# A change to a kernel

A Trainium2 kernel in Tile. Each change is traced through the code before it is run; then its result is given, and at the end why.

## The reference

~~~python
import numpy as np
def setup_inputs():
    m, k, n = 2048, 2048, 2048
    return {
        "a": np.random.randn(m, k).astype(np.float32),
        "b": np.random.randn(k, n).astype(np.float32),
        "gamma": np.random.randn(n).astype(np.float32),
        "eps": np.float32(1e-5),
    }
def reference(a: np.ndarray, b: np.ndarray, gamma: np.ndarray, eps: np.float32) -> np.ndarray:
    x = np.matmul(a, b)
    rms = np.sqrt(np.mean(x ** 2, axis=-1, keepdims=True) + eps)
    return (gamma * x / rms).astype(np.float32)
import numpy as _np_drawn
_drawn = setup_inputs
def setup_inputs():
    _np_drawn.random.seed(86419146)
    return _drawn()
~~~

## The kernel

This version passes the check below.

~~~python
from contextlib import ExitStack
import concourse.bass as bass
import concourse.tile as tile
from concourse import bass_utils, mybir
from concourse._compat import with_exitstack
from concourse.masks import make_identity
FP32 = mybir.dt.float32
BF16 = mybir.dt.bfloat16
FP16 = mybir.dt.float16
I32 = mybir.dt.int32
ACTF = mybir.ActivationFunctionType
ALU = mybir.AluOpType
@with_exitstack
def kernel_body(
    ctx: ExitStack,
    tc: tile.TileContext,
    a: bass.AP,
    b: bass.AP,
    gamma: bass.AP,
    eps: float,
    out: bass.AP,
):
    nc = tc.nc
    P = 128
    M, K = a.shape
    _, N = b.shape
    KT = K // P
    KP = KT // 2
    W2 = 2 * P
    MB = M // P
    CH = 512
    NCH = N // CH
    HALF = N // 2
    HB = 4
    NG = MB // 2
    G0 = HB // 2
    PAIR = G0 - 1
    G2 = G0 + 2
    KQ = KP // 2
    ctx.enter_context(tc.manual_schedule())
    consts = ctx.enter_context(tc.tile_pool(name="consts", bufs=1))
    a_pool = ctx.enter_context(tc.tile_pool(name="a_pool", bufs=2))
    sq_pool = ctx.enter_context(tc.tile_pool(name="sq_pool", bufs=1))
    stat_pool = ctx.enter_context(tc.tile_pool(name="stat_pool", bufs=4))
    msq_pool = ctx.enter_context(tc.tile_pool(name="msq_pool", bufs=8))
    psum = ctx.enter_context(tc.tile_pool(name="psum", bufs=1, space=bass.MemoryType.PSUM))
    inv_sqrt_n = 1.0 / float(N) ** 0.5
    tbank = psum.tile([P, CH], FP32, name="tbank")
    acc = [psum.tile([P, CH], FP32, name=f"acc_{n}") for n in range(7)]
    early = consts.tile([P, 6 * 2048], BF16, name="early")
    head_at = consts.tile([P, KT, HB, P], BF16, name="head_at")
    head_flat = head_at.rearrange("p t r m -> p (t r m)")
    raw = [[consts.tile([P, 2, HALF], BF16, name=f"b_{j}_{kp}") for kp in range(KP)]
           for j in range(2)]
    t_left = consts.tile([P, 3, KP, CH], BF16, name="t_left")
    t_right = early.rearrange("p (s k n) -> p s k n", s=3, k=KP)
    sums = [t_left, t_right]
    a0f = early[:, 0:2048].bitcast(FP32).rearrange("p (r k) -> p r k", r=HB)
    NAH = 6
    ah_slot = [early[:, 6144 + s * 1024:6144 + (s + 1) * 1024].rearrange("p (r k) -> p r k", r=HB)
               for s in range(NAH)]
    at_even = consts.tile([P, 2, KT, P], FP16, name="at_even")
    at_odd = head_flat.bitcast(FP16)[:, 0:2 * K].rearrange("p (b t m) -> p b t m", b=2, t=KT)
    x_slot = [consts.tile([P, HALF], FP32, name=f"x_{n}") for n in range(8)]
    gamma_sb = consts.tile([P, N], FP32, name="gamma_sb")
    a16_first = consts.tile([P, K], FP16, name="a16_first")
    a16_slot = {HB: x_slot[2 * HB - 1].bitcast(FP16), HB + 1: a16_first}
    t_two = {2: a16_first.bitcast(BF16), 3: head_flat[:, 2 * K:3 * K], 4: head_flat[:, 3 * K:4 * K]}
    t_two = {s: t.rearrange("p (k n) -> p k n", k=KQ) for s, t in t_two.items()}
    y_two = x_slot[5].bitcast(FP16).rearrange("p (s k m) -> p s k m", s=4, k=KQ)
    a16_half = consts.tile([P, HALF], FP16, name="a16_half")
    s_sum = {s: consts.tile([P, KP, P], FP16, name=f"s_{s}") for s in (2, 3, 4)}
    def at(mb):
        return (at_even, at_odd)[(mb // 2) % 2][:, mb % 2]
    def copy_on(engine):
        return nc.scalar.copy if engine == "A" else nc.vector.tensor_copy
    def add(out, in0, in1, op=ALU.add):
        nc.vector.tensor_tensor(out=out, in0=in0, in1=in1, op=op)
    for h, queue in enumerate((nc.sync, nc.scalar)):
        queue.dma_start(out=a0f[:, 2 * h:2 * h + 2, :],
                        in_=a[2 * h * P:(2 * h + 2) * P, 0:W2].rearrange("(r p) k -> p r k", p=P))
    def ah(kp):
        return ah_slot[(kp - 1) % NAH]
    def load_b(j, kp):
        for t in range(2):
            lo = kp * W2 + t * P
            nc.gpsimd.dma_start(out=raw[j][kp][:, t, :],
                                in_=b[lo:lo + P, j * HALF:(j + 1) * HALF])
    def load_head(kp):
        nc.gpsimd.dma_start(
            out=ah(kp),
            in_=a[0:HB * P, kp * W2:(kp + 1) * W2].rearrange("(r p) k -> p r k", p=P))
        load_b(0, kp)
    a32 = {}
    def load_half(mb, h):
        if h == 0:
            a32[mb] = a_pool.tile([P, K], FP32, name="a32")
        nc.gpsimd.dma_start(out=a32[mb][:, h * HALF:(h + 1) * HALF],
                            in_=a[mb * P:(mb + 1) * P, h * HALF:(h + 1) * HALF])
    def load_block(mb):
        if mb == HB + 4:
            a32[mb] = head_flat[:, 2 * K:].bitcast(FP32)
        else:
            a32[mb] = a_pool.tile([P, K], FP32, name="a32")
        nc.gpsimd.dma_start(out=a32[mb], in_=a[mb * P:(mb + 1) * P, :])
    def load_gamma(j):
        half = slice(j * HALF, (j + 1) * HALF)
        nc.gpsimd.dma_start(out=gamma_sb[:, half], in_=gamma[half].partition_broadcast(P))
    pace = consts.tile([P, 1], FP32, name="pace")
    def wait_for(src):
        nc.gpsimd.tensor_copy(out=pace, in_=src)
    load_b(0, 0)
    identity_f = t_left[:, 2, KP - 1, 0:2 * P].bitcast(FP32)
    make_identity(nc, identity_f)
    for kp in range(1, 4):
        load_head(kp)
    warm = sq_pool.tile([P, 2 * CH], BF16, name="sq")
    nc.vector.memset(warm, 0.0)
    nc.vector.memset(pace, 1.0)
    nc.scalar.activation(out=pace, in_=pace, func=ACTF.Sqrt)
    identity = consts.tile([P, P], BF16, name="identity")
    nc.vector.tensor_copy(out=identity, in_=identity_f)
    identity_h = consts.tile([P, P], FP16, name="identity_h")
    nc.vector.tensor_copy(out=identity_h, in_=identity_f)
    def busy(times):
        for _ in range(times):
            nc.tensor.matmul(acc[0], warm[:, 0:P], warm[:, 0:CH], start=True, stop=True)
    busy(8)
    def transpose_first():
        bank = [tbank, acc[6]]
        view = [b.rearrange("p (r m) -> p r m", r=HB) for b in bank]
        for t in range(2):
            for r in range(HB):
                nc.tensor.matmul(view[t][:, r, :], a0f[:, r, t * P:(t + 1) * P], identity_f,
                                 is_transpose=True, start=(r == 0), stop=(r == HB - 1))
        for t, copy in enumerate((nc.vector.tensor_copy, nc.scalar.copy)):
            for h in range(2):
                copy(out=head_at[:, t, 2 * h:2 * h + 2, :], in_=view[t][:, 2 * h:2 * h + 2, :])
    def transpose_head(kp):
        view = tbank.bitcast(BF16).rearrange("p (t r m) -> p t r m", t=2, r=HB)
        for t in range(2):
            for r in range(HB):
                nc.tensor.matmul(
                    view[:, t, r, :], ah(kp)[:, r, t * P:(t + 1) * P], identity,
                    is_transpose=True,
                    start=(t == 0 and r == 0), stop=(t == 1 and r == HB - 1),
                )
        nc.vector.tensor_copy(out=head_at[:, 2 * kp:2 * kp + 2, :, :], in_=view)
    a16 = {}
    def transpose_half(mb, h, bank):
        view = bank.bitcast(FP16).rearrange("p (g m) -> p g m", m=P)
        for n in range(8):
            kt = h * 8 + n
            nc.tensor.matmul(
                view[:, n, :], a16[mb][:, kt * P:(kt + 1) * P], identity_h,
                is_transpose=True, start=(n == 0), stop=(n == 7),
            )
        return view
    def take_transposed(mb, h, view, copy):
        copy(out=at(mb)[:, h * 8:(h + 1) * 8, :], in_=view)
    msq = {}
    n_sq = {}
    def new_msq(mb):
        msq[mb] = msq_pool.tile([P, NCH + 1], FP32, name="msq")
        n_sq[mb] = 1
    for mb in range(HB):
        new_msq(mb)
        nc.gpsimd.memset(msq[mb][:, 0:1], float(eps))
    norm = {}
    factor = {}
    def row_norm(mb):
        n2 = stat_pool.tile([P, 2], FP32, name="n2")
        for h in range(2):
            junk = sq_pool.tile([P, 2 * CH], BF16, name="sq")
            nc.scalar.activation(out=junk, in_=a32[mb][:, h * HALF:(h + 1) * HALF],
                                 func=ACTF.Square, scale=2.0 ** -8, accum_out=n2[:, h:h + 1])
        norm[mb] = stat_pool.tile([P, 1], FP32, name="norm")
        nc.scalar.activation(out=norm[mb], in_=n2[:, 0:1], func=ACTF.Sqrt, bias=n2[:, 1:2],
                             scale=1.0)
    def row_factor(mb):
        s = stat_pool.tile([P, 1], FP32, name="s")
        nc.vector.tensor_scalar_max(out=s, in0=norm.pop(mb), scalar1=1e-18)
        nc.vector.reciprocal(out=s, in_=s)
        nc.vector.tensor_single_scalar(out=s.bitcast(I32), in_=s.bitcast(I32),
                                       scalar=0x7F800000, op=ALU.bitwise_and)
        new_msq(mb)
        nc.vector.tensor_scalar(out=msq[mb][:, 0:1], in0=s, scalar1=s, scalar2=float(eps),
                                op0=ALU.mult, op1=ALU.mult)
        factor[mb] = s
    def row_apply(mb):
        a16[mb] = a16_slot[mb]
        nc.vector.tensor_scalar_mul(out=a16[mb], in0=a32.pop(mb), scalar1=factor.pop(mb))
    def prepare(mb):
        row_factor(mb)
        src, f = a32.pop(mb), factor.pop(mb)
        for h, dst in enumerate((a16_half, src.bitcast(FP16)[:, 0:HALF])):
            nc.vector.tensor_scalar_mul(out=dst, in0=src[:, h * HALF:(h + 1) * HALF], scalar1=f)
            nc.sync.dma_start_transpose(at(mb)[:, h * KP:(h + 1) * KP, :], dst)
    x_half = {}
    slot_of = {(r, h): r + HB * h for r in range(HB) for h in range(2)}
    for n, slots in enumerate(((0, 4, 1, 5), (2, 6, 3, 7), (0, 4, 1, 6), (7, 3, 2, 4),
                               (6, 1, 0, 3), (4, 2, 7, 1))):
        for m, slot in enumerate(slots):
            slot_of[HB + 2 * n + m % 2, m // 2] = slot
    def x_tile(mb, h):
        if (mb, h) not in x_half:
            x_half[mb, h] = x_slot[slot_of[mb, h]]
        return x_half[mb, h]
    def x_chunk(mb, c):
        return x_tile(mb, c // 2)[:, (c % 2) * CH:(c % 2 + 1) * CH]
    def square_of(mb, src):
        c = n_sq[mb]
        n_sq[mb] += 1
        sq = sq_pool.tile([P, 2 * CH], BF16, name="sq")
        nc.scalar.activation(out=sq[:, 0:src.shape[-1]], in_=src, func=ACTF.Square,
                             scale=inv_sqrt_n, accum_out=msq[mb][:, c:c + 1])
    def square_half(mb, h):
        square_of(mb, x_tile(mb, h))
    pre_of = {}
    rms_of = {}
    def take_pre(mb):
        pre_of[mb] = stat_pool.tile([P, 1], FP32, name="pre")
        add(pre_of[mb], msq[mb][:, 0:1], msq[mb][:, 1:2])
    def root(last, part):
        rms = stat_pool.tile([P, 1], FP32, name="rms")
        nc.scalar.activation(out=rms, in_=last, func=ACTF.Sqrt, bias=part, scale=1.0)
        return rms
    def inverse(rms):
        r = stat_pool.tile([P, 1], FP32, name="r")
        nc.vector.reciprocal(out=r, in_=rms)
        return r
    def square_right(mb):
        square_half(mb, 1)
        rms_of[mb] = root(msq[mb][:, 2:3], pre_of.pop(mb))
    def rows(mb, lo, hi):
        return out[mb * P:(mb + 1) * P, lo:hi]
    inverse_of = {}
    def finish(mb, order=(0, 1)):
        if mb not in inverse_of:
            inverse_of[mb] = inverse(rms_of.pop(mb))
        for h in order:
            x = x_half.pop((mb, h))
            nc.vector.scalar_tensor_tensor(
                out=x, in0=x, scalar=inverse_of[mb], in1=gamma_sb[:, h * HALF:(h + 1) * HALF],
                op0=ALU.mult, op1=ALU.mult)
            nc.sync.dma_start(out=rows(mb, h * HALF, (h + 1) * HALF), in_=x)
    def quarter(g, r, c):
        if g < G0:
            return head_at[:, c::2, 2 * g + r, :]
        return at(2 * g + r)[:, c::2, :]
    def sum_of(g, s):
        if s == 1:
            return quarter(g, 1, 0)
        return s_sum[s].bitcast(BF16) if g < G0 else s_sum[s]
    def a_sums(g, which, chained=True):
        a11, a12, a21, a22 = (quarter(g, r, c) for r in range(2) for c in range(2))
        terms = {3: (a22, sum_of(g, 2), ALU.subtract) if chained else (a11, a21, ALU.subtract),
                 1: (a21, a22, ALU.add),
                 2: (sum_of(g, 1), a11, ALU.subtract), 4: (a12, sum_of(g, 2), ALU.subtract)}
        for s in which:
            x, y, op = terms[s]
            nc.vector.tensor_tensor(out=sum_of(g, s), in0=x, in1=y, op=op)
    def b_quarter(j, kp, r, c):
        return raw[j][kp][:, r, c * CH:(c + 1) * CH]
    def b_diff(j, kp):
        add(sums[j][:, 1, kp, :], b_quarter(j, kp, 1, 1), b_quarter(j, kp, 0, 1), ALU.subtract)
    def b_rest(j, kp):
        b11, t1, b21, b22 = (b_quarter(j, kp, r, c) for r in range(2) for c in range(2))
        t2, t4 = sums[j][:, 0, kp, :], sums[j][:, 2, kp, :]
        add(t1, t1, b11, ALU.subtract)
        add(t2, b22, t1, ALU.subtract)
        add(t4, b21, t2, ALU.subtract)
    def product_matmul(g, j, m, bank, kp, start):
        lhsT = {1: lambda: quarter(g, 0, 0), 2: lambda: quarter(g, 0, 1),
                3: lambda: sum_of(g, 4), 4: lambda: quarter(g, 1, 1), 5: lambda: sum_of(g, 1),
                6: lambda: sum_of(g, 2), 7: lambda: sum_of(g, 3)}[m]()
        rhs = {1: lambda: b_quarter(j, kp, 0, 0), 2: lambda: b_quarter(j, kp, 1, 0),
               3: lambda: b_quarter(j, kp, 1, 1), 4: lambda: sums[j][:, 2, kp, :],
               5: lambda: b_quarter(j, kp, 0, 1), 6: lambda: sums[j][:, 0, kp, :],
               7: lambda: sums[j][:, 1, kp, :]}[m]()
        nc.tensor.matmul(bank, lhsT[:, kp, :], rhs, start=(start and kp == 0),
                         stop=(kp == KP - 1), skip_group_check=not start)
    def product(g, j, m, bank, start=True):
        for kp in range(KP):
            product_matmul(g, j, m, bank, kp, start)
    def z_two(h, j, k):
        return b_quarter(j, h * KQ + k, 1, 0)
    def b_two(s):
        for k in range(KQ):
            z11, z12, z21, z22 = (z_two(h, j, k) for h in range(2) for j in range(2))
            out, x, y = {1: (z12, z12, z11), 2: (t_two[2][:, k, :], z22, z12),
                         3: (t_two[3][:, k, :], z22, z12),
                         4: (t_two[4][:, k, :], z21, t_two[2][:, k, :])}[s]
            add(out, x, y, ALU.subtract)
    def a_two(g, r, h):
        return at(2 * (g + r))[:, 1::2, :][:, h * KQ:(h + 1) * KQ, :]
    def a_two_sums(g):
        a11, a12, a21, a22 = (a_two(g, r, h) for r in range(2) for h in range(2))
        y1, y2, y3, y4 = (y_two[:, n] for n in range(4))
        add(y3, a11, a21, ALU.subtract)
        add(y1, a21, a22)
        add(y2, y1, a11, ALU.subtract)
        add(y4, a12, y2, ALU.subtract)
    def step(g, m, bank):
        for k in range(KQ):
            lhsT = {1: lambda: a_two(g, 0, 0), 2: lambda: a_two(g, 0, 1),
                    3: lambda: y_two[:, 3], 4: lambda: a_two(g, 1, 1), 5: lambda: y_two[:, 0],
                    6: lambda: y_two[:, 1], 7: lambda: y_two[:, 2]}[m]()
            rhs = {1: lambda: z_two(0, 0, k), 2: lambda: z_two(1, 0, k), 3: lambda: z_two(1, 1, k),
                   4: lambda: t_two[4][:, k, :], 5: lambda: z_two(0, 1, k),
                   6: lambda: t_two[2][:, k, :], 7: lambda: t_two[3][:, k, :]}[m]()
            nc.tensor.matmul(bank, lhsT[:, k, :], rhs, start=(m in (1, 7) and k == 0),
                             stop=(k == KQ - 1), skip_group_check=m not in (1, 7))
    def head_rhs(c, kt):
        return raw[c // 2][kt // 2][:, kt % 2, (c % 2) * CH:(c % 2 + 1) * CH]
    def head_matmul(bank, r, c, kt):
        nc.tensor.matmul(bank, head_at[:, kt, r, :], head_rhs(c, kt),
                         start=(kt == 0), stop=(kt == KT - 1))
    later = [("b", kp) for kp in range(KP)] + [("a", n) for n in range(4)]
    def load_later(n):
        for _ in range(min(n, len(later))):
            kind, which = later.pop(0)
            load_b(1, which) if kind == "b" else load_half(HB + which // 2, which % 2)
    groups1 = [(r, c) for r in range(HB) for c in range(2)][:-1]
    last1 = (HB - 1, 1)
    banks = dict(zip(groups1, acc))
    def stream(kp, before, when):
        order = [(g, kt) for kt in (2 * kp, 2 * kp + 1) for g in groups1]
        if kp == KP - 1:
            def place(x):
                n, t = groups1.index(x[0]), x[1] % 2
                return (0, t, n) if n < 3 else (1, n, t)
            order.sort(key=place)
        for n, (g, kt) in enumerate(order):
            if n == when:
                for work in before:
                    work()
            head_matmul(banks[g], *g, kt)
    def stream_in_parts(g, kp):
        for t in range(2):
            nc.tensor.matmul(tbank, head_at[:, 2 * kp + t, g[0], :],
                             head_rhs(g[1], 2 * kp + t), start=(t == 0), stop=(t == 1))
        x = x_chunk(*g)
        if kp == 0:
            nc.scalar.copy(out=x, in_=tbank)
        else:
            add(x, tbank, x)
    def evict(groups, engines):
        for g, engine in zip(groups, engines):
            copy_on(engine)(out=x_chunk(*g), in_=banks[g])
    transpose_first()
    busy(4)
    for kp in range(KP):
        if kp + 4 < KP:
            load_head(kp + 4)
        else:
            load_later(1)
        before = [lambda: transpose_head(kp + 1)] if kp + 1 < KP else []
        if kp == KP - 2:
            before.append(lambda: a_sums(PAIR, (3,), False))
        stream(kp, before, len(groups1) + {0: 5, 1: 3}.get(kp, 2))
        if kp == KP - 1:
            evict(groups1, "ADADADA")
        stream_in_parts(last1, kp)
        if kp > 0:
            b_diff(0, kp - 1)
        if 0 < kp < KP - 2:
            b_rest(0, kp - 1)
    load_later(2)
    plain = [(r, c) for r in range(2) for c in (2, 3)]
    banks = dict(zip(plain, acc))
    u2, u4, p7 = acc[4:7]
    def stream_right(kp):
        first, second = ([(g, 2 * kp + t) for g in plain] for t in range(2))
        if kp == 0:
            for both in zip(first, second):
                for g, kt in both:
                    head_matmul(banks[g], *g, kt)
            product_matmul(PAIR, 1, 1, u2, kp, True)
            product_matmul(PAIR, 1, 2, u4, kp, True)
            return
        product_matmul(PAIR, 1, 1, u2, kp, True)
        for g, kt in first:
            head_matmul(banks[g], *g, kt)
        if kp == KP - 1:
            product_matmul(PAIR, 1, 7, p7, kp - 1, True)
        product_matmul(PAIR, 1, 2, u4, kp, True)
        if kp < KP - 1:
            product_matmul(PAIR, 1, 7, p7, kp - 1, True)
        for g, kt in second:
            head_matmul(banks[g], *g, kt)
    for kp in range(KP):
        load_later(1)
        b_diff(1, kp)
        stream_right(kp)
        if kp % 2 == 0:
            square_half(kp // 2, 0)
        if kp > 0:
            b_rest(1, kp - 1)
        if kp == 0:
            b_diff(0, KP - 1)
            b_rest(0, KP - 3)
        if kp == 1:
            b_rest(0, KP - 2)
            b_rest(0, KP - 1)
        if kp in (2, 3, 4):
            a_sums(PAIR, ((1,), (2,), (4,))[kp - 2])
    for j in (1, 0):
        load_gamma(j)
    load_block(HB + 2)
    r2, r3 = HB - 2, HB - 1
    x11, x12, x21, x22 = (x_chunk(r, c) for r in (r2, r3) for c in (2, 3))
    copy_on("A")(out=x11, in_=u2)
    product_matmul(PAIR, 1, 7, p7, KP - 1, True)
    b_rest(1, KP - 1)
    add(x11, u4, x11)
    evict(plain[:1], "A")
    row_norm(HB)
    row_norm(HB + 1)
    product(PAIR, 1, 6, u2, start=False)
    nc.vector.tensor_copy(out=u4, in_=u2)
    row_factor(HB)
    row_apply(HB)
    evict(plain[1:2], "D")
    row_factor(HB + 1)
    row_apply(HB + 1)
    evict(plain[2:3], "A")
    product(PAIR, 1, 3, acc[0])
    product(PAIR, 1, 5, u4, start=False)
    turned = [transpose_half(HB, h, (tbank, acc[1])[h]) for h in range(2)]
    take_transposed(HB, 0, turned[0], nc.scalar.copy)
    take_transposed(HB, 1, turned[1], nc.vector.tensor_copy)
    load_block(HB + 3)
    for r in range(HB):
        take_pre(r)
    square_right(0)
    evict(plain[3:], "A")
    square_right(1)
    def turn(h):
        view = transpose_half(HB + 1, h, (tbank, acc[2])[h])
        take_transposed(HB + 1, h, view, nc.vector.tensor_copy)
    for kp in range(KP):
        if kp == 6:
            turn(0)
        product_matmul(PAIR, 1, 4, u2, kp, False)
    turn(1)
    load_block(HB + 4)
    a_sums(G0, (3, 1, 2), False)
    def pair_ends():
        nc.scalar.copy(out=x22, in_=p7)
        nc.scalar.copy(out=x12, in_=u4)
        add(x21, u2, x22)
        add(x22, x12, x22)
        add(x12, acc[0], x12)
    halves = [(g, j) for g in range(G0, NG) for j in range(2)]
    B1, B2, B3, B7 = (acc[1], acc[0]), acc[3:5], (acc[6], acc[5]), acc[2]
    def chunks(n):
        g, j = halves[n]
        return [x_chunk(2 * g + r, 2 * j + c) for r in range(2) for c in range(2)]
    def do(n, m, copies=True):
        if n >= len(halves) or n < 0:
            return
        g, j = halves[n]
        b1, b2, b3 = B1[n % 2], B2[n % 2], B3[n % 2]
        if g >= G2:
            b1 = b2
        product(g, j, m, {1: b1, 2: b1, 3: b3, 4: b2, 5: b3, 6: b2, 7: B7}[m],
                start=m in (1, 7))
        if m == 1 and g >= G2:
            nc.scalar.copy(out=chunks(n)[0], in_=b2)
        elif m == 1:
            nc.scalar.copy(out=b2, in_=b1)
        elif m == 6:
            nc.scalar.copy(out=b3, in_=b2)
        elif m == 7 and copies:
            nc.scalar.copy(out=chunks(n)[2], in_=B7)
    def take(n, what, engine="A"):
        x11, x12, x21, x22 = chunks(n)
        if what == 11:
            copy_on(engine)(out=x11, in_=B1[n % 2])
        elif what == 12:
            copy_on(engine)(out=x12, in_=B3[n % 2])
        elif what == 22:
            add(x22, B3[n % 2], x21)
        else:
            add(x21, B2[n % 2], x21)
    def load_after(src, mb):
        wait_for(src)
        load_block(mb)
    def first_segment():
        n, g, j = 0, G0, 0
        nxt = 2 * g + 2
        do(n, 1)
        do(n, 7, False)
        finish(0, (1,))
        pair_ends()
        do(n, 2)
        row_norm(nxt)
        a_sums(g, (4,))
        finish(0, (0,))
        do(n, 6)
        do(n + 1, 1)
        prepare(nxt)
        do(n, 5)
        nc.scalar.copy(out=chunks(n)[2], in_=B7)
        take(n, 22)
        row_norm(nxt + 1)
        take(n, 11)
        finish(1)
        do(n, 4)
        take(n, 21)
        prepare(nxt + 1)
        square_half(2 * g + 1, j)
    X2, W2, Y2 = tbank, B1[1], B1[0]
    def first_sums(n):
        return [chunks(m)[0] for m in (n - 2, n - 1, n, n + 1)]
    def segment(n):
        g, j = halves[n]
        ra, rb, nxt = 2 * g, 2 * g + 1, 2 * g + 2
        more = g + 1 < NG
        if g >= G2 and (g - G2) % 2 == 1 and j == 0:
            block_segment(n)
            return
        first = g >= G2 and (g - G2) % 2 == 0
        do(n, 6)
        own = nxt + (g == NG - 2)
        if j == 0:
            finish(ra - 1)
            row_norm(own)
        elif g == G0:
            square_right(r2)
        do(n - 1, 3)
        take(n - 1, 12)
        if j == 0:
            square_right(ra - 2)
            prepare(own)
            a_sums(g, (4,))
            finish(ra - 2, (0, 1) if g < NG - 2 else (0,))
        else:
            if not first:
                square_half(ra, 0)
            if g == G0:
                square_right(r3)
                finish(r2, (1, 0))
            elif g == G0 + 1:
                finish(r3, (1,))
            elif g == G2:
                b_two(4)
            elif not first and g > G2:
                finish(ra - 2)
        if g < G2:
            do(n, 2)
            take(n, 11)
        if g == G2 - 1 and j == 1:
            b_two(3)
            b_two(1)
        do(n + 1, 1)
        if j == 1 and g + 2 < NG:
            wait_for(at(nxt + 1)[:, KT - 1, 0:1])
            if G0 < g < NG - 3:
                load_block(nxt + 2)
                wait_for(a32[nxt + 2][:, 0:1])
            load_block(nxt + 3)
        if j == 1:
            if first:
                a_two_sums(g)
            a_sums(g + 1, (1, 2))
        do(n, 7)
        if j == 0 and g < NG - 2:
            row_norm(nxt + 1)
        if j == 1:
            a_sums(g + 1, (3,))
            if g == NG - 3:
                row_norm(nxt + 2)
        do(n, 5)
        take(n, 22)
        if j == 0 and g == NG - 2:
            finish(ra - 2, (1,))
        if j == 1:
            take_pre(rb)
            if not first:
                take_pre(ra)
        do(n, 4)
        take(n, 21)
        if j == 0:
            square_half(rb, 0)
            if g < NG - 2:
                prepare(nxt + 1)
            if g == G2:
                b_two(2)
        else:
            if g == NG - 3:
                prepare(nxt + 2)
            if not first:
                square_right(rb)
            if g == G0:
                finish(r3, (0,))
    def block_segment(n):
        g, j = halves[n]
        ra, rb, nxt = 2 * g, 2 * g + 1, 2 * g + 2
        x00, x01, x10, x11 = first_sums(n)
        do(n, 6)
        step(g - 1, 1, X2)
        nc.scalar.copy(out=W2, in_=X2)
        row_norm(nxt)
        do(n - 1, 3)
        step(g - 1, 2, W2)
        step(g - 1, 6, X2)
        nc.scalar.copy(out=Y2, in_=X2)
        square_right(ra - 1)
        add(x00, W2, x00)
        prepare(nxt)
        load_after(at(nxt)[:, KT - 1, 0:1], nxt + 2)
        do(n + 1, 1)
        take(n - 1, 12)
        square_half(ra - 2, 0)
        finish(ra - 1)
        step(g - 1, 5, Y2)
        step(g - 1, 7, W2)
        step(g - 1, 4, X2)
        add(x11, Y2, x11)
        row_norm(nxt + 1)
        add(x10, W2, x10)
        add(x11, W2, x11)
        take_pre(ra - 2)
        do(n, 7)
        add(x10, X2, x10)
        a_sums(g, (4,))
        prepare(nxt + 1)
        step(g - 1, 3, Y2)
        do(n, 5)
        take(n, 22)
        add(x01, Y2, x01)
        square_right(ra - 2)
        do(n, 4)
        take(n, 21)
        square_half(rb, 0)
    def last_group():
        n = len(halves) - 2
        g = NG - 1
        ra, rb = 2 * g, 2 * g + 1
        x11, x12, x21, x22 = zip(chunks(n), chunks(n + 1))
        xa, xb = x_tile(ra, 0), x_tile(rb, 0)
        gam = [gamma_sb[:, c * CH:(c + 1) * CH] for c in range(NCH)]
        gam_left = gamma_sb[:, 0:HALF]
        def scaled_gamma(x, src, r, gamma_of_x):
            nc.vector.scalar_tensor_tensor(out=x, in0=src, scalar=r, in1=gamma_of_x,
                                           op0=ALU.mult, op1=ALU.mult)
        def by_r(x, r):
            nc.scalar.activation(out=x, in_=x, func=ACTF.Copy, scale=r)
        def by_r_pool(x, r):
            nc.gpsimd.tensor_scalar(out=x, in0=x, scalar1=r, scalar2=1.0,
                                    op0=ALU.mult, op1=ALU.mult)
        b2, b3 = [B2[(n + j) % 2] for j in range(2)], [B3[(n + j) % 2] for j in range(2)]
        x00, x01 = first_sums(n)[0:2]
        do(n, 6)
        step(g - 1, 1, X2)
        nc.scalar.copy(out=W2, in_=X2)
        square_right(rb - 2)
        do(n - 1, 3)
        step(g - 1, 2, W2)
        step(g - 1, 6, X2)
        nc.scalar.copy(out=Y2, in_=X2)
        finish(rb - 2)
        take(n - 1, 12)
        add(x00, W2, x00)
        do(n + 1, 1)
        step(g - 1, 5, Y2)
        step(g - 1, 7, W2)
        step(g - 1, 4, X2)
        square_half(ra - 2, 0)
        add(x11[1], Y2, x11[1])
        a_sums(g, (4,))
        add(x11[0], W2, x11[0])
        add(x11[1], W2, x11[1])
        take_pre(ra - 2)
        square_of(ra, x11[1])
        do(n, 5)
        nc.scalar.copy(out=x22[0], in_=b3[0])
        add(x11[0], X2, x11[0])
        step(g - 1, 3, Y2)
        add(x01, Y2, x01)
        square_right(ra - 2)
        do(n + 1, 6)
        finish(ra - 2)
        do(n, 7)
        add(x22[0], x21[0], x22[0])
        add(b2[0], b2[0], x21[0])
        add(x11[1], x11[1], gam[2], ALU.mult)
        do(n + 1, 5)
        nc.scalar.copy(out=x22[1], in_=b3[1])
        square_of(rb, x22[0])
        wide = a_pool.tile([P, K], FP32, name="a32")
        chunk = [wide[:, c * CH:(c + 1) * CH] for c in range(NCH)]
        add(chunk[1], x22[0], gam[1], ALU.mult)
        pre_b = stat_pool.tile([P, 1], FP32, name="part")
        add(pre_b, msq[rb][:, 0:1], msq[rb][:, 1:2])
        do(n, 3)
        take(n, 12)
        square_half(ra, 0)
        pre_a = stat_pool.tile([P, 1], FP32, name="pre")
        nc.vector.tensor_scalar(out=pre_a, in0=msq[ra][:, 0:1], scalar1=msq[ra][:, 1:2],
                                scalar2=msq[ra][:, 2:3], op0=ALU.add, op1=ALU.add)
        add(xa, xa, gam_left, ALU.mult)
        do(n + 1, 3)
        take(n + 1, 12)
        square_of(ra, x12[1])
        rms_a = root(msq[ra][:, 3:4], pre_a)
        r_a = inverse(rms_a)
        other = X2
        product(g, 1, 7, other)
        nc.scalar.copy(out=x21[1], in_=other)
        left, mid = xa[:, 0:CH], xa[:, CH:]
        by_r(left, r_a)
        nc.sync.dma_start(out=rows(ra, 0, CH), in_=left)
        by_r_pool(mid, r_a)
        nc.sync.dma_start(out=rows(ra, CH, HALF), in_=mid)
        by_r_pool(x11[1], r_a)
        add(b2[1], b2[1], x21[1])
        add(x22[1], x21[1], x22[1])
        scaled_gamma(x12[1], x12[1], r_a, gam[3])
        nc.sync.dma_start(out=rows(ra, HALF, N), in_=x_tile(ra, 1))
        do(n, 4)
        square_of(rb, b2[0])
        square_of(rb, x22[1])
        add(xb[:, 0:CH], b2[0], gam[0], ALU.mult)
        part = stat_pool.tile([P, 1], FP32, name="part")
        nc.vector.tensor_scalar(out=part, in0=pre_b, scalar1=msq[rb][:, 2:3],
                                scalar2=msq[rb][:, 3:4], op0=ALU.add, op1=ALU.add)
        add(chunk[3], x22[1], gam[3], ALU.mult)
        do(n + 1, 4)
        last_sq = stat_pool.tile([P, 1], FP32, name="last_sq")
        sq = sq_pool.tile([P, 2 * CH], BF16, name="sq")
        nc.scalar.activation(out=sq[:, 0:CH], in_=b2[1], func=ACTF.Square, scale=inv_sqrt_n,
                             accum_out=last_sq)
        r_b = inverse(root(last_sq, part))
        nc.vector.tensor_scalar_mul(out=xb[:, 0:CH], in0=xb[:, 0:CH], scalar1=r_b)
        nc.sync.dma_start(out=rows(rb, 0, CH), in_=xb[:, 0:CH])
        by_r(wide.rearrange("p (c n) -> p c n", n=CH)[:, 1::2, :], r_b)
        scaled_gamma(chunk[2], b2[1], r_b, gam[2])
        nc.sync.dma_start(out=rows(rb, CH, N), in_=wide[:, CH:])
    first_segment()
    for n in range(1, len(halves) - 2):
        segment(n)
    last_group()
_INS = ['a', 'b', 'gamma', 'eps']
_OUTS = [((2048, 2048), 'float32')]
_NUMBERS = {'eps': 9.999999747378752e-06}
def kernel(**inputs):
    import numpy as _np
    import concourse.bacc as _bacc
    import concourse.tile as _tile
    from concourse import mybir as _mybir
    from concourse.bass_utils import run_bass_kernel_spmd as _run
    nc = _bacc.Bacc("TRN2", target_bir_lowering=False, num_devices=1)
    arrays, args = {}, []
    for name in _INS:
        if name in _NUMBERS:
            args.append(_NUMBERS[name])
            continue
        a = _np.ascontiguousarray(inputs[name])
        if a.dtype.kind in "iu":
            a = a.astype(_np.int64)
        arrays[f"in_{name}_dram"] = a
        args.append(nc.dram_tensor(f"in_{name}_dram", a.shape, _mybir.dt.from_np(a.dtype), kind="ExternalInput").ap())
    for i, (shape, dtype) in enumerate(_OUTS):
        dt = _mybir.dt.from_np(_np.dtype(dtype))
        args.append(nc.dram_tensor(f"out_{i}_dram", shape, dt, kind="ExternalOutput").ap())
    with _tile.TileContext(nc) as tc:
        kernel_body(tc, *args)
    r = _run(nc, [arrays], core_ids=[0])
    got = tuple(r.results[0][f"out_{i}_dram"] for i in range(len(_OUTS)))
    return got[0]
~~~

## The check

Each version is built for the chip and then run in the instruction-level simulator with its race detector on. The run must end, and the outputs must be finite and agree with the reference within bounds. A version can fail by a data race, a semaphore race, a deadlock, NaN or inf, wrong values, a read of memory that it has not written, or a refusal by the build. The simulator fills memory that was never written with NaN and refuses most reads of bytes that still belong to an earlier tile. Tile gives a tile its slot at its first write; tiles of one tag take their slots in the order in which the code first writes them, while other ready work may be reordered; a deadlock over slots is found when the kernel is built. The race detector takes semaphore waits and drains, with what follows from them, as order. Queue order serves between TensorE's matmuls and transposes, except in the row-tile case below; on another engine it does not order a compute instruction's write after an earlier compute instruction's read, whatever the distance. It also counts as data races, when nothing orders them, two engines on one PSUM bank and 32-partition quadrant, reads included; two matmuls from different row tiles of one tiling mode into one bank and quadrant; and two Pool instructions in which different Q7 cores both read or both write the same 16 partitions, the cores being counted from each operand's start partition. A wait on an engine's compute instruction covers its earlier compute instructions. Most reads of SBUF or PSUM bytes last written under another tensor's name are refused, padding included.

## Change 1, to the kernel above

~~~diff
--- before.py
+++ after.py
@@ -68,8 +68,10 @@
     t_two = {2: a16_first.bitcast(BF16), 3: head_flat[:, 2 * K:3 * K], 4: head_flat[:, 3 * K:4 * K]}
     t_two = {s: t.rearrange("p (k n) -> p k n", k=KQ) for s, t in t_two.items()}
     y_two = x_slot[5].bitcast(FP16).rearrange("p (s k m) -> p s k m", s=4, k=KQ)
+    x_last = t_left[:, 1, 0:KQ, :].rearrange("p k n -> p (k n)").bitcast(FP32)
     a16_half = consts.tile([P, HALF], FP16, name="a16_half")
     s_sum = {s: consts.tile([P, KP, P], FP16, name=f"s_{s}") for s in (2, 3, 4)}
+    s3_last = a16_half.rearrange("p (k m) -> p k m", k=KP)
     def at(mb):
         return (at_even, at_odd)[(mb // 2) % 2][:, mb % 2]
     def copy_on(engine):
@@ -204,7 +206,8 @@
             slot_of[HB + 2 * n + m % 2, m // 2] = slot
     def x_tile(mb, h):
         if (mb, h) not in x_half:
-            x_half[mb, h] = x_slot[slot_of[mb, h]]
+            last = (mb, h) == (MB - 1, 1)
+            x_half[mb, h] = x_last if last else x_slot[slot_of[mb, h]]
         return x_half[mb, h]
     def x_chunk(mb, c):
         return x_tile(mb, c // 2)[:, (c % 2) * CH:(c % 2 + 1) * CH]
@@ -251,6 +254,8 @@
     def sum_of(g, s):
         if s == 1:
             return quarter(g, 1, 0)
+        if s == 3 and g == NG - 1:
+            return s3_last
         return s_sum[s].bitcast(BF16) if g < G0 else s_sum[s]
     def a_sums(g, which, chained=True):
         a11, a12, a21, a22 = (quarter(g, r, c) for r in range(2) for c in range(2))
@@ -310,6 +315,39 @@
                    4: lambda: t_two[4][:, k, :], 5: lambda: z_two(0, 1, k),
                    6: lambda: t_two[2][:, k, :], 7: lambda: t_two[3][:, k, :]}[m]()
             nc.tensor.matmul(bank, lhsT[:, k, :], rhs, start=(m in (1, 7) and k == 0),
+                             stop=(k == KQ - 1), skip_group_check=m not in (1, 7))
+    def z_seven(h, j):
+        return sums[j][:, 1, h * KQ:(h + 1) * KQ, :]
+    t_seven = {}
+    y_seven = []
+    def room_seven():
+        first = a_pool.tile([P, K], FP32, name="a32").bitcast(BF16)
+        last = a_pool.tile([P, K], FP32, name="a32")
+        for s, t in ((3, first[:, 0:K]), (2, first[:, K:]), (4, last.bitcast(BF16)[:, 0:K])):
+            t_seven[s] = t.rearrange("p (k n) -> p k n", k=KQ)
+        y = last.bitcast(FP16)[:, K:].rearrange("p (s k m) -> p s k m", s=4, k=KQ)
+        y_seven.extend(y[:, n] for n in range(4))
+    def b_seven(s):
+        z11, z12, z21, z22 = (z_seven(h, j) for h in range(2) for j in range(2))
+        out, x, y = {1: (z12, z12, z11), 2: (t_seven[2], z22, z12), 3: (t_seven[3], z22, z12),
+                     4: (t_seven[4], z21, t_seven[2])}[s]
+        add(out, x, y, ALU.subtract)
+    def a_seven(r, h):
+        return sum_of(NG - 2 + r, 3)[:, h * KQ:(h + 1) * KQ, :]
+    def a_seven_sums():
+        a11, a12, a21, a22 = (a_seven(r, h) for r in range(2) for h in range(2))
+        y1, y2, y3, y4 = y_seven
+        add(y1, a21, a22)
+        add(y2, y1, a11, ALU.subtract)
+        add(y3, a11, a21, ALU.subtract)
+        add(y4, a12, y2, ALU.subtract)
+    def step_seven(m, bank):
+        lhsT = {1: a_seven(0, 0), 2: a_seven(0, 1), 3: y_seven[3], 4: a_seven(1, 1),
+                5: y_seven[0], 6: y_seven[1], 7: y_seven[2]}[m]
+        rhs = {1: z_seven(0, 0), 2: z_seven(1, 0), 3: z_seven(1, 1), 4: t_seven[4],
+               5: z_seven(0, 1), 6: t_seven[2], 7: t_seven[3]}[m]
+        for k in range(KQ):
+            nc.tensor.matmul(bank, lhsT[:, k, :], rhs[:, k, :], start=(m in (1, 7) and k == 0),
                              stop=(k == KQ - 1), skip_group_check=m not in (1, 7))
     def head_rhs(c, kt):
         return raw[c // 2][kt // 2][:, kt % 2, (c % 2) * CH:(c % 2 + 1) * CH]
@@ -635,6 +673,48 @@
         do(n, 4)
         take(n, 21)
         square_half(rb, 0)
+    def put(n, what):
+        x11, x12, x21, x22 = chunks(n)
+        if what == 22:
+            nc.scalar.copy(out=x22, in_=B3[n % 2])
+        else:
+            nc.scalar.copy(out=x21, in_=B2[n % 2])
+    def group_without_seven():
+        n = len(halves) - 4
+        g = NG - 2
+        ra, rb, last = 2 * g, 2 * g + 1, 2 * g + 3
+        do(n, 6)
+        finish(ra - 1)
+        row_norm(last)
+        do(n - 1, 3)
+        take(n - 1, 12)
+        a_sums(g, (4,))
+        prepare(last)
+        do(n + 1, 1)
+        square_right(ra - 2)
+        finish(ra - 2, (1,))
+        room_seven()
+        b_seven(3)
+        b_seven(1)
+        b_seven(2)
+        do(n, 5)
+        put(n, 22)
+        do(n, 4)
+        put(n, 21)
+        do(n + 1, 6)
+        do(n, 3)
+        take(n, 12)
+        do(n + 2, 1)
+        a_sums(g + 1, (1, 2))
+        b_seven(4)
+        a_sums(g + 1, (3,))
+        a_seven_sums()
+        do(n + 1, 5)
+        put(n + 1, 22)
+        finish(ra - 2, (0,))
+        a_two_sums(g)
+        do(n + 1, 4)
+        put(n + 1, 21)
     def last_group():
         n = len(halves) - 2
         g = NG - 1
@@ -653,39 +733,59 @@
                                     op0=ALU.mult, op1=ALU.mult)
         b2, b3 = [B2[(n + j) % 2] for j in range(2)], [B3[(n + j) % 2] for j in range(2)]
         x00, x01 = first_sums(n)[0:2]
+        before = [chunks(n - 2), chunks(n - 1)]
+        step_seven(1, B7)
+        nc.scalar.copy(out=W2, in_=B7)
         do(n, 6)
+        step_seven(6, B7)
+        nc.scalar.copy(out=Y2, in_=B7)
+        step_seven(2, W2)
+        for c in (2, 3):
+            add(before[0][c], W2, before[0][c])
+        step_seven(5, Y2)
+        nc.scalar.copy(out=x21[1], in_=Y2)
+        step_seven(7, X2)
+        nc.scalar.copy(out=x21[0], in_=X2)
+        square_half(rb - 2, 0)
+        add(x21[1], X2, x21[1])
+        step_seven(3, Y2)
+        for c in (2, 3):
+            add(before[1][c], Y2, before[1][c])
+        take_pre(rb - 2)
+        square_right(rb - 2)
+        do(n - 1, 3)
+        take(n - 1, 12)
+        step_seven(4, B7)
+        add(x21[0], B7, x21[0])
+        add(b2[0], b2[0], x21[0])
+        finish(rb - 2)
         step(g - 1, 1, X2)
         nc.scalar.copy(out=W2, in_=X2)
-        square_right(rb - 2)
-        do(n - 1, 3)
-        step(g - 1, 2, W2)
+        do(n + 1, 1)
         step(g - 1, 6, X2)
         nc.scalar.copy(out=Y2, in_=X2)
-        finish(rb - 2)
-        take(n - 1, 12)
+        step(g - 1, 2, W2)
         add(x00, W2, x00)
-        do(n + 1, 1)
         step(g - 1, 5, Y2)
-        step(g - 1, 7, W2)
+        add(x11[1], Y2, x11[1])
+        square_half(ra - 2, 0)
+        step(g - 1, 7, B7)
+        add(x11[0], B7, x11[0])
+        add(x11[1], B7, x11[1])
+        step(g - 1, 3, Y2)
+        add(x01, Y2, x01)
+        take_pre(ra - 2)
+        square_right(ra - 2)
         step(g - 1, 4, X2)
-        square_half(ra - 2, 0)
-        add(x11[1], Y2, x11[1])
+        add(x11[0], X2, x11[0])
         a_sums(g, (4,))
-        add(x11[0], W2, x11[0])
-        add(x11[1], W2, x11[1])
-        take_pre(ra - 2)
-        square_of(ra, x11[1])
+        do(n + 1, 6)
+        add(b2[1], b2[1], x21[1])
+        finish(ra - 2)
         do(n, 5)
         nc.scalar.copy(out=x22[0], in_=b3[0])
-        add(x11[0], X2, x11[0])
-        step(g - 1, 3, Y2)
-        add(x01, Y2, x01)
-        square_right(ra - 2)
-        do(n + 1, 6)
-        finish(ra - 2)
-        do(n, 7)
+        square_of(ra, x11[1])
         add(x22[0], x21[0], x22[0])
-        add(b2[0], b2[0], x21[0])
         add(x11[1], x11[1], gam[2], ALU.mult)
         do(n + 1, 5)
         nc.scalar.copy(out=x22[1], in_=b3[1])
@@ -693,8 +793,7 @@
         wide = a_pool.tile([P, K], FP32, name="a32")
         chunk = [wide[:, c * CH:(c + 1) * CH] for c in range(NCH)]
         add(chunk[1], x22[0], gam[1], ALU.mult)
-        pre_b = stat_pool.tile([P, 1], FP32, name="part")
-        add(pre_b, msq[rb][:, 0:1], msq[rb][:, 1:2])
+        add(x22[1], x21[1], x22[1])
         do(n, 3)
         take(n, 12)
         square_half(ra, 0)
@@ -703,31 +802,27 @@
                                 scalar2=msq[ra][:, 2:3], op0=ALU.add, op1=ALU.add)
         add(xa, xa, gam_left, ALU.mult)
         do(n + 1, 3)
-        take(n + 1, 12)
-        square_of(ra, x12[1])
+        square_of(ra, b3[1])
         rms_a = root(msq[ra][:, 3:4], pre_a)
+        add(chunk[3], x22[1], gam[3], ALU.mult)
         r_a = inverse(rms_a)
-        other = X2
-        product(g, 1, 7, other)
-        nc.scalar.copy(out=x21[1], in_=other)
         left, mid = xa[:, 0:CH], xa[:, CH:]
         by_r(left, r_a)
         nc.sync.dma_start(out=rows(ra, 0, CH), in_=left)
         by_r_pool(mid, r_a)
         nc.sync.dma_start(out=rows(ra, CH, HALF), in_=mid)
         by_r_pool(x11[1], r_a)
-        add(b2[1], b2[1], x21[1])
-        add(x22[1], x21[1], x22[1])
-        scaled_gamma(x12[1], x12[1], r_a, gam[3])
+        scaled_gamma(x12[1], b3[1], r_a, gam[3])
         nc.sync.dma_start(out=rows(ra, HALF, N), in_=x_tile(ra, 1))
+        square_of(rb, x22[1])
+        pre_b = stat_pool.tile([P, 1], FP32, name="part")
+        nc.vector.tensor_scalar(out=pre_b, in0=msq[rb][:, 0:1], scalar1=msq[rb][:, 1:2],
+                                scalar2=msq[rb][:, 2:3], op0=ALU.add, op1=ALU.add)
         do(n, 4)
         square_of(rb, b2[0])
-        square_of(rb, x22[1])
         add(xb[:, 0:CH], b2[0], gam[0], ALU.mult)
         part = stat_pool.tile([P, 1], FP32, name="part")
-        nc.vector.tensor_scalar(out=part, in0=pre_b, scalar1=msq[rb][:, 2:3],
-                                scalar2=msq[rb][:, 3:4], op0=ALU.add, op1=ALU.add)
-        add(chunk[3], x22[1], gam[3], ALU.mult)
+        add(part, pre_b, msq[rb][:, 3:4])
         do(n + 1, 4)
         last_sq = stat_pool.tile([P, 1], FP32, name="last_sq")
         sq = sq_pool.tile([P, 2 * CH], BF16, name="sq")
@@ -740,8 +835,9 @@
         scaled_gamma(chunk[2], b2[1], r_b, gam[2])
         nc.sync.dma_start(out=rows(rb, CH, N), in_=wide[:, CH:])
     first_segment()
-    for n in range(1, len(halves) - 2):
+    for n in range(1, len(halves) - 4):
         segment(n)
+    group_without_seven()
     last_group()
 _INS = ['a', 'b', 'gamma', 'eps']
 _OUTS = [((2048, 2048), 'float32')]
~~~

### Trace

1. The hunks, in order.
   - `x_last`: fp32 view of `t_left[:, 1, 0:KQ, :]`. `s3_last`: view of `a16_half`.
   - `x_tile`: block 15, half 1 moves from slot 1 to `x_last`.
   - `sum_of`: s=3 of group 7 goes to `s3_last`.
   - `*_seven` helpers: a second-level scheme for product 7 of groups 6 and 7, with two `a32` tiles, `sums[j][:, 1]`, and banks `B7`, `W2`, `X2`, `Y2`.
   - `put` and `group_without_seven`: replace segments 8 and 9.
   - `last_group`: reordered, `step_seven` calls added, `do(n, 7)` and `product(g, 1, 7, other)` removed, statistics regrouped.
   - Driver loop: segments 1..7, then the two functions.

2. Shapes. `t_left[:, 1, 0:4, :]` is 4·512 bf16, or 4096 bytes, which is 1024 fp32 and equals `HALF`. It starts at byte 8192 of the row, so it is aligned. `s3_last` is 8·128 = 1024 fp16, all of `a16_half`. In `room_seven`, `first` as bf16 has 4096 elements, split 2048+2048. `last` gives 2048 bf16 and 2048 fp16, which is 4·4·128. All fit, and no new space is allocated.

3. Pool tag `a32`, two slots. Does the order of first writes block? The sequence is block 14, block 15, `first`, `last`, `wide`. `first` is first written by `b_seven(3)`, after `prepare(14)` (end of segment 7) and `prepare(last)`. `last` is first written by `b_seven(4)`, after `prepare(15)`. `wide` is first written by `add(chunk[1], ...)`, after `step_seven(7, X2)`, the last reader of `first`, and `step_seven(4, B7)`, the last reader of `last`. Every releasing access comes earlier in the code, so no cycle forms.

4. Unwritten bytes. `b_seven(3)` and `b_seven(2)` write `t_seven[3]` and `t_seven[2]`; `b_seven(4)` writes `t_seven[4]`; `a_seven_sums` writes all four `y_seven`. All precede the first `step_seven`. The third-sum operand of group 6 is in `s_sum[3]`, written by segment 7's `a_sums(g + 1, (3,))` after `do(7, 7)` had read group 5's. Group 7's is written by `a_sums(g + 1, (3,))` into `a16_half`, after `prepare(15)` and its DMA transpose, which Tile must order as a write after a read. The accesses are visible under the same tensor.

5. Does overwriting `sums[1][:, 1, 0:4]` in `b_seven(1)` harm a product 7? The last `do(n, 7)` is now n=7, in segment 7, before it. Does the order of sums hold? 3 is z22−z12, then 1 overwrites z12 with z12−z11, 2 is z22 minus that, and 4 is z21−t2. This is the Winograd set, as in `b_two` (3, 1, 2, 4).

6. Is `x_last` written while its old content is still needed? `z_seven(0, 0)` occupies the same bytes. Its readers are `b_seven(1)` and `step_seven(1, B7)`. The first write is `nc.scalar.copy(out=x21[1], in_=Y2)`, after both. The other steps read `t_left` rows 4..7 of index 1, or other tiles. Both views belong to `t_left`, so no foreign-name read arises.

7. Slots of x: (12,0)=6, (13,0)=1, (12,1)=0, (13,1)=3, (14,0)=4, (15,0)=2, (14,1)=7. Earlier owners: slot 1 was (8,1), finished in segment 7. Slot 3 was (11,0) and slot 4 was (11,1), finished by `finish(ra - 1)`. Slot 2 was (10,1), finished by `finish(ra - 2, (1,))`. Slot 7 was (10,0), finished by `finish(ra - 2, (0,))` before `do(n + 1, 1)` of `last_group` writes (14,1). Each old read precedes the new write.

8. Banks in `group_without_seven`, n=8: B2=acc[3], B3=acc[6]; n=9: acc[4], acc[5]. `do(8, 6)` copies into acc[6], freed by `take(6, 12)` in segment 7. `do(7, 3)` and `take(7, 12)` free acc[5] before `do(9, 6)` copies into it. `put(8, 22)` reads acc[6] before `do(8, 3)`; `put(8, 21)` reads acc[3] before `do(10, 1)` starts there. `put(9, 21)` precedes `do(11, 1)` in acc[4]. `do(9, 6)` reads `s_sum[2]` before `a_sums(7, (1, 2))` overwrites it; `do(9, 3)` reads `s_sum[4]` before `a_sums(g, (4,))` in `last_group`. Closed.

9. `step_seven` arithmetic. B7 = M1 and is copied to W2. B7 += M6 gives U2 and is copied to Y2. W2 += M2 is product 7 for group 6, half 0, added to `before[0]` chunks 2 and 3. Y2 += M5 is copied to `x21[1]`; X2 = M7 is copied to `x21[0]` and added to `x21[1]`, giving group 7, half 1. Y2 += M3 is group 6, half 1, added to `before[1]`. B7 += M4 completes `x21[0]`. Each copy precedes the next accumulation in its bank. All four quadrants are right.

10. Accumulating onto ScalarE or VectorE data needs the written bits set. The Trainium skill's PSUM page says engine writes leave the bits alone and a matmul sets those of its columns. Banks acc[0] and acc[1] have taken full 512-column matmuls, and only M1 and M7 use `start`, in B7 and X2, where nothing open is lost. `add(b2[0], b2[0], x21[0])` follows the copy of U2 to acc[6], so product 5 receives no product 7 in advance; `b2[1]` follows `do(n + 1, 6)` likewise.

11. The later `step` calls: X2 restarts at M1 after `add(x21[1], X2, ...)`; W2 and Y2 are recopied after the `before` adds. M7 now lands in B7, last read by `add(x21[0], B7, ...)`. `x11[1]` gets U4 and M7, `x11[0]` gets M7 and U2+M4, `x00` M1+M2, and `x01` U4+M3. `do(n + 1, 1)` writes `x11[1]` before its first add. `a_two_sums(6)` ran earlier, with blocks 12 and 14 present.

12. Statistics. Row 13: `square_half` follows the W2 adds, `square_right` the Y2 adds. Row 12: `x00` and `x01` are complete before their squares. Row 14: columns 1 (`x11[1]`), 2 (left half) and 3 (`b3[1]`), all before the gamma products of the squared SBUF data. Row 15: columns 1 and 2 go into `pre_b`, column 3 into `part`, then `last_sq`. No chunk is missed or counted twice.

13. Operand legality. `scaled_gamma(x12[1], b3[1], ...)` has one PSUM tensor input; the PSUM page forbids only two. The GpSimd calls keep SBUF operands. `b_seven` inputs all start at partition 0, so no quadrant mismatch exists. The matmul pairs are fp16 by bf16, as in `step`.

14. Synchronization. No hand-written semaphore is added; Tile orders the accesses, including same-bank accesses by two engines. The only loads removed with segments 8 and 9 are none: their load condition `g + 2 < NG` is false at g=6. Block 15 is loaded in segment 7.

15. Precision. One more of the products passes through a second level with rounded bf16 and fp16 sums, on operands already differenced. The numerical bound is not printed, so this is the residual risk, but the growth is modest.

16. Weighing. No certain fault was met. The riskiest new access is `x_last` over `z_seven(0, 0)`; it closes because `step_seven(1, B7)` precedes `nc.scalar.copy(out=x21[1], in_=Y2)`. The forecast is a pass, with wrong values by rounding as the remote alternative.

Verdict before the run: it passes the check (chance of passing: 88 in 100).

### Result

The version passed the check. It also gave the right result on a Trainium2 chip.

## Why change 1 passed

A near version produced NaN or inf:

~~~text
NonfiniteError: the PE array's copy of I-1781's weights has 262 nan elements, 1.59912109375%
~~~

From that version to this one:

~~~diff
--- before.py
+++ after.py
@@ -69,4 +69,5 @@
     t_two = {s: t.rearrange("p (k n) -> p k n", k=KQ) for s, t in t_two.items()}
     y_two = x_slot[5].bitcast(FP16).rearrange("p (s k m) -> p s k m", s=4, k=KQ)
+    x_last = t_left[:, 1, 0:KQ, :].rearrange("p k n -> p (k n)").bitcast(FP32)
     a16_half = consts.tile([P, HALF], FP16, name="a16_half")
     s_sum = {s: consts.tile([P, KP, P], FP16, name=f"s_{s}") for s in (2, 3, 4)}
@@ -201,10 +202,11 @@
     slot_of = {(r, h): r + HB * h for r in range(HB) for h in range(2)}
     for n, slots in enumerate(((0, 4, 1, 5), (2, 6, 3, 7), (0, 4, 1, 6), (7, 3, 2, 4),
-                               (6, 1, 0, 3), (4, 2, 7, 5))):
+                               (6, 1, 0, 3), (4, 2, 7, 1))):
         for m, slot in enumerate(slots):
             slot_of[HB + 2 * n + m % 2, m // 2] = slot
     def x_tile(mb, h):
         if (mb, h) not in x_half:
-            x_half[mb, h] = x_slot[slot_of[mb, h]]
+            last = (mb, h) == (MB - 1, 1)
+            x_half[mb, h] = x_last if last else x_slot[slot_of[mb, h]]
         return x_half[mb, h]
     def x_chunk(mb, c):
~~~

The new schedule needs a home for row block 15's right half much earlier: `nc.scalar.copy(out=x21[1], in_=Y2)` now runs in the middle of the `step_seven` calls. In the kernel before the change that tile was slot 1 and was first written after `finish(rb - 2)` had released block 13's left half from slot 1. Now slot 1 is still live at that point. `x_last` gives the tile bytes that are already dead: `z_seven(0, 0)` has its last readers in `b_seven(1)` and `step_seven(1, B7)`, both earlier.

The near version used slot 5 instead, and `y_two` is `x_slot[5].bitcast(FP16)`. `a_two_sums(g)` fills `y_two` at the end of `group_without_seven`, while `step(g - 1, 6, X2)` and later steps read it as weights. The 2048-byte chunk `x21[1]` covers the first two of its four 1024-byte sums. Fp32 halves read as fp16 give NaN when the five exponent bits are all ones and the mantissa is nonzero: about 1/32 of the low halves, or 1/64 of all elements, roughly 256 of 16384. The message's 262 at 1.599% matches. I-1781 is likely a matmul of `step(g - 1, 6, X2)`, the first reader.

The deciding rule comes from the code: Tile orders both accesses, but order does not restore overwritten bytes.

The trace in hindsight. The forecast was right. Step 6 decided it: it named the readers of `z_seven(0, 0)` and placed `step_seven(1, B7)` before the first write of `x_last`. Step 7 never asked why slot 1 or the free-looking slot 5 would not serve, and no step tested `y_two` against the x tiles. In this version no row block after 5 is mapped to slot 5, so that omission hides no fault. Step 15 rested on bounds that are not printed; the pass settles that the extra rounding stays within them. Step 3's finding that the `a32` slots form no cycle is settled too, and the chip result is reported separately as right.

To carry over. When a reordering makes a tile's first write earlier, list every view of the bytes given to it, bitcast aliases such as `y_two` included, and find each view's last reader before that write.
